# A change to a kernel

A Trainium2 kernel in Tile. Each change is traced through the code before it is run; then its result is given, and at the end why.

## The inputs

From the reference program:

~~~python
D_MODEL = 1024
BATCH = 1
SEQ = 512
DEPTH = 2
CHUNK = 64
POOL_WIDTH = D_MODEL // 2
POOL_WINDOWS = (2, 4, 8, 16)
N_POOL_GROUPS = len(POOL_WINDOWS)
POOL_GROUP = POOL_WIDTH // N_POOL_GROUPS
SB_WIDTH = D_MODEL - POOL_WIDTH
SB_HEAD_DIM = 64
SB_HEADS = SB_WIDTH // SB_HEAD_DIM
Q_BLOCK = 128
IN_WIDTH = POOL_WIDTH + 3 * SB_WIDTH
D_FF = 2816
N_EXPERTS = 8
TOP_K = 2
EXPERT_FF = 2816
MOE_BLOCK = 256
N_DENSE = (DEPTH + 1) // 2
N_MOE = DEPTH // 2
DN_ALPHA = (2 * DEPTH) ** 0.25
DN_BETA = (8 * DEPTH) ** -0.25
LN_EPS = 1e-5
kernel_name = "hymba_pool_stickbreak_deepnorm_moe"
_drawn_inputs = setup_inputs
def setup_inputs(seed: int = 0) -> dict:
    key = jax.random.key(seed)
    ks = jax.random.split(key, 24)
    f32 = jnp.float32
    nrm = lambda k, shape, s: jax.random.normal(k, shape, f32) * s
    x = jax.random.normal(ks[0], (BATCH, SEQ, D_MODEL), f32)
    ln_in_g = 1.0 + nrm(ks[1], (D_MODEL,), 0.02)
    ln_in_b = nrm(ks[2], (D_MODEL,), 0.02)
    w_in = nrm(ks[3], (DEPTH, D_MODEL, IN_WIDTH), D_MODEL ** -0.5)
    w_in = w_in.at[:, :, POOL_WIDTH + 2 * SB_WIDTH:].multiply(DN_BETA)
    pool_w = nrm(ks[4], (DEPTH, N_POOL_GROUPS, POOL_GROUP, POOL_GROUP), POOL_GROUP ** -0.5)
    pool_scale = 1.0 + nrm(ks[5], (DEPTH, POOL_WIDTH), 0.1)
    w_out = nrm(ks[6], (DEPTH, D_MODEL, D_MODEL), D_MODEL ** -0.5) * DN_BETA
    ln1_g = 1.0 + nrm(ks[7], (DEPTH, D_MODEL), 0.02)
    ln1_b = nrm(ks[8], (DEPTH, D_MODEL), 0.02)
    ffn_wg = nrm(ks[9], (N_DENSE, D_MODEL, D_FF), D_MODEL ** -0.5)
    ffn_wu = nrm(ks[10], (N_DENSE, D_MODEL, D_FF), D_MODEL ** -0.5)
    ffn_wd = nrm(ks[11], (N_DENSE, D_FF, D_MODEL), D_FF ** -0.5) * DN_BETA
    moe_router = nrm(ks[12], (N_MOE, D_MODEL, N_EXPERTS), D_MODEL ** -0.5)
    moe_wg = nrm(ks[13], (N_MOE, N_EXPERTS, D_MODEL, EXPERT_FF), D_MODEL ** -0.5)
    moe_wu = nrm(ks[14], (N_MOE, N_EXPERTS, D_MODEL, EXPERT_FF), D_MODEL ** -0.5)
    moe_wd = nrm(ks[15], (N_MOE, N_EXPERTS, EXPERT_FF, D_MODEL), EXPERT_FF ** -0.5) * DN_BETA
    ln2_g = 1.0 + nrm(ks[16], (DEPTH, D_MODEL), 0.02)
    ln2_b = nrm(ks[17], (DEPTH, D_MODEL), 0.02)
    return {"x": x, "ln_in_g": ln_in_g, "ln_in_b": ln_in_b, "w_in": w_in, "pool_w": pool_w,
            "pool_scale": pool_scale, "w_out": w_out, "ln1_g": ln1_g, "ln1_b": ln1_b,
            "ffn_wg": ffn_wg, "ffn_wu": ffn_wu, "ffn_wd": ffn_wd, "moe_router": moe_router,
            "moe_wg": moe_wg, "moe_wu": moe_wu, "moe_wd": moe_wd, "ln2_g": ln2_g, "ln2_b": ln2_b}
def setup_inputs(seed=0):
    import zlib
    import numpy as np
    out = dict(_drawn_inputs(seed))
    spreads = {}
    factors = {}
    for name, (base, spread) in spreads.items():
        noise = np.random.default_rng([zlib.crc32(name.encode()), seed]).standard_normal(out[name].shape)
        drawn = base * np.exp(spread * noise) if base else spread * noise
        out[name] = __import__('jax').numpy.asarray(drawn.astype(out[name].dtype))
    for name, factor in factors.items():
        out[name] = (out[name] * factor).astype(out[name].dtype)
    return out
~~~

## The kernel

This version passes the check below. Parts that the changes do not touch are left out, as marked.

~~~python
# ... lines 1 to 3 stand in the diff
F32 = mybir.dt.float32
F32R = mybir.dt.float32r
F16 = mybir.dt.float16
BF16 = mybir.dt.bfloat16
I32 = mybir.dt.int32
U32 = mybir.dt.uint32
AF = mybir.ActivationFunctionType
ALU = mybir.AluOpType
AX = mybir.AxisListType
PSUM = mybir.MemoryType.PSUM if hasattr(mybir, "MemoryType") else bass.MemoryType.PSUM
DRAM = bass.MemoryType.DRAM
P = 128
D = 1024
S = 512
NT = S // P
KD = D // P
DEPTH = 2
WINDOWS = (2, 4, 8, 16)
HD = 64
NPAIR = 4
FF = 2816
NF = FF // P
NE = 8
ALPHA = (2 * DEPTH) ** 0.25
EPS = 1e-5
WS = 256.0
XS = 1.0 / 256.0
N0 = 144
HB = N0 // 2
NCHUNK = -(-S // N0)
ROWS = NCHUNK * N0
# ... lines 35 to 52 stand in the diff
        nc.vector.tensor_copy(self.ntri, tri)
        self.ones16 = cp.tile([P, P], BF16, name="ones16")
        nc.gpsimd.memset(self.ones16, 1.0)
        self.before16 = cp.tile([P, P], BF16, name="before16")
        nc.gpsimd.affine_select(out=self.before16, in_=self.ones16, pattern=[[1, P]], base=0,
                                channel_multiplier=-1, compare_op=ALU.is_gt, fill=0.0)
        self.mhalf = cp.tile([P, 1], F32, name="mhalf")
        nc.vector.memset(self.mhalf, -0.5)
        self.rcnt = cp.tile([P, 16], F32, name="rcnt")
        for t in range(16):
            nc.gpsimd.memset(self.rcnt[:, t:t + 1], 1.0 / (t + 1))
        it = cp.tile([P, NE], I32, name="it")
        nc.gpsimd.iota(it, pattern=[[1, NE]], base=0, channel_multiplier=0)
        self.iota8 = cp.tile([P, NE], F32, name="iota8")
        nc.vector.tensor_copy(self.iota8, it)
    def pool_params(self, l, mp):
        nc = self.nc
        raw = self.load(self.a["pool_w"][l], 4 * P)[:, :4 * P]
        ph = mp.tile([P, 4 * P], F32R, name="pw_h")
        nc.vector.tensor_copy(ph, raw)
        pl = mp.tile([P, 4 * P], F32R, name="pw_l")
        nc.vector.tensor_tensor(pl, raw, ph.bitcast(F32), op=ALU.subtract)
        ps = mp.tile([P, 4], F32, name="pw_s")
        nc.scalar.dma_start(ps, self.a["pool_scale"][l])
        return ph, pl, ps
    def load(self, src, n):
        self.n_raw += 1
        pool = self.rps[0 if self.n_raw % 7 < 2 else -1]
        raw = pool.tile([P, 2048], F32, tag="raw", name="raw")
# ... lines 82 to 96 stand in the diff
        nc.scalar.dma_start(gt, g.to_broadcast([P, D]))
# ... lines 98 to 108 stand in the diff
        nc.vector.tensor_scalar(ve, mv[:, 1:2], EPS, None, op0=ALU.add)
        rs = sp.tile([P, 1], F32, tag="rs", name="rs")
# ... lines 111 to 153 stand in the diff
        if scale == 1.0:
            nc.vector.tensor_tensor(l, src, h.bitcast(F32), op=ALU.subtract)
        else:
# ... lines 157 to 177 stand in the diff
        ps = self.pa.tile([P, 512], F32, tag="acc", name="pool_ps")
        nc.tensor.matmul(ps, ph[:, gs], dh, start=True, stop=False)
# ... lines 180 to 354 stand in the diff
        rows = kp.tile([P, NT, 2], I32, name="rows")
# ... lines 356 to 361 stand in the diff
                tc.tile_pool(name="pg", bufs=2, space=PSUM) as self.pg, \
                tc.tile_pool(name="py", bufs=2, space=PSUM) as self.py:
            self.rps, self.n_raw = [self.rps[0], rb], -1
            self.experts([(a["moe_gu"][e], a["moe_wd"][e], X[e * ROWS:e * ROWS + N0]) for e in range(NE)])
            n = nc.values_load(n_ovf[0:1, 0:1], min_val=0, max_val=NOVF)
            with tc.For_i(0, n) as i:
                eng = [mybir.EngineType.SP]
                e = nc.values_load(table[0:1, 0, bass.ds(i, 1)], engines=eng, min_val=0, max_val=NE - 1)
                r = nc.values_load(table[0:1, 1, bass.ds(i, 1)], engines=eng, min_val=0, max_val=NE * ROWS - N0)
                self.experts([(a["moe_gu"][bass.ds(e, 1)].rearrange("a f p c -> (a f) p c"),
                               a["moe_wd"][bass.ds(e, 1)].rearrange("a q p c -> (a q) p c"), X[bass.ds(r, N0)])])
        with tc.tile_pool(name="fin", bufs=1) as fp:
            gt, bt = self.ln_params(fp, g2, b2)
            for tt in range(NT):
# ... lines 376 to 387 left out
                self.ln_tile(f, f, gt, bt)
                nc.sync.dma_start(out[tt * P:(tt + 1) * P, :], f)
    def route(self, h, hs, X, gates, rows, table, n_ovf):
        nc, tc, a = self.nc, self.tc, self.a
        mm = nc.tensor.matmul
        with tc.tile_pool(name="route", bufs=1) as rp, \
                tc.tile_pool(name="pr", bufs=2, space=PSUM) as pr:
            raw = rp.tile([P, KD * NE], F32, name="r_raw")
            nc.scalar.dma_start(raw, a["moe_router"])
            rt = rp.tile([P, KD, 2 * NE], F32R, name="rt")
            r3 = raw.rearrange("p (k e) -> p k e", e=NE)
# ... lines 399 to 405 stand in the diff
                for k in range(KD):
                    mm(ps[:, :2 * NE], hh[:, k, ts], rt[:, k, :], start=(k == 0), stop=(k == KD - 1))
                for k in range(KD):
                    mm(ps[:, 2 * NE:], hl[:, k, ts], rt[:, k, :NE], start=(k == 0), stop=(k == KD - 1))
                lg = rp.tile([P, NE], F32, tag="lgs", name="lgs", bufs=2)
                nc.vector.tensor_reduce(lg, ps.rearrange("p (a e) -> p e a", a=3), op=ALU.add, axis=AX.X)
                top = rp.tile([P, 8], F32, tag="top", name="top", bufs=2)
                nc.vector.max(out=top, in_=lg)
                ix = rp.tile([P, 8], U32, tag="ix", name="ix", bufs=2)
                nc.vector.max_index(out=ix, in_max=top, in_values=lg)
                ef = rp.tile([P, 2], F32, tag="ef", name="ef", bufs=2)
# ... lines 417 to 423 stand in the diff
                nc.vector.tensor_scalar(gates[:, tt, :], ex, sm, None, op0=ALU.mult)
                oh = rp.tile([P, 2, NE], F32, tag="oh", name="oh", bufs=2)
                for s in range(2):
                    nc.vector.tensor_scalar(oh[:, s, :], self.iota8, ef[:, s:s + 1], None, op0=ALU.is_equal)
                nc.vector.tensor_tensor(chosen[:, tt, :], oh[:, 0, :], oh[:, 1, :], op=ALU.add)
                pp = pr.tile([P, NE], F32, tag="pos", name="pos")
                mm(pp, self.before16, chosen[:, tt, :], start=True, stop=(tt == 0))
                for t2 in range(tt):
                    mm(pp, self.ones16, chosen[:, t2, :], start=False, stop=(t2 == tt - 1))
                rf = rp.tile([P, 2], F32, tag="rf", name="rf", bufs=2)
                pq = rp.tile([P, 2, NE], F32, tag="pq", name="pq", bufs=2)
# ... lines 435 to 450 left out
            M = NE * NC
            vf = val.rearrange("p e k -> p (e k)")
            acc = rp.tile([P, M], F32, tag="pref", name="pref", bufs=2)
            nc.vector.tensor_copy(acc, vf)
            sh = 1
            while sh < M:
# ... lines 457 to 459 left out
                acc, sh = nx, 2 * sh
# ... lines 461 to 476 left out
    def experts(self, jobs):
        first = self.gather(jobs[0])
# ... lines 479 to 481 left out
        for j in range(n):
            hid = hids.setdefault(j, {})
# ... lines 484 to 489 left out
    def gather(self, job):
# ... lines 491 to 495 left out
        for k0 in range(0, KD, 2):
            ps = self.py.tile([P, 512], F32, tag="tr", name="xt_ps")
# ... lines 498 to 501 left out
            src = ps[:, :2 * N0].rearrange("p (k c) -> p k c", k=2)
            ks = slice(k0, k0 + 2)
            nc.scalar.activation(xT[:, ks, 0, :], src, AF.Copy, scale=XS)
            nc.vector.scalar_tensor_tensor(xT[:, ks, 1, :], src, XS, xT[:, ks, 0, :].bitcast(F32), op0=ALU.mult,
                                           op1=ALU.subtract)
            nc.scalar.activation(x16[:, ks, :], xT[:, ks, 0, :].bitcast(F32), AF.Copy)
        return xT, x16
    def both(self, ps, wh, wl, x, x16, n):
        mm = self.nc.tensor.matmul
        for k in range(n):
            mm(ps[:, :2 * N0], wh(k), x(k), start=(k == 0), stop=False, skip_group_check=True)
# ... lines 513 to 519 stand in the diff
            for k in range(KD):
                mm(ps[:, s, :2 * N0], wh[:, k, c], xT[:, k].rearrange("p a n -> p (a n)"), start=(k == 0), stop=False,
                   skip_group_check=True)
            for k in range(KD):
                mm(ps[:, s, :N0], wl[:, k, c], x16[:, k, :], start=False, stop=(k == KD - 1), skip_group_check=True)
        gu = ep.tile([P, 2, N0], F32, tag="gus", name="gus", bufs=2)
        nc.vector.tensor_reduce(gu, ps[:, :, :2 * N0].rearrange("p s (a n) -> p s n a", a=2), op=ALU.add, axis=AX.X)
        sg = ep.tile([P, N0], F32, tag="sg", name="sg", bufs=2)
        nc.scalar.activation(sg, gu[:, 0, :], AF.Silu)
        hf = ep.tile([P, N0], F32, tag="hf", name="hf", bufs=2)
        nc.vector.scalar_tensor_tensor(hf, sg, XS, gu[:, 1, :], op0=ALU.mult, op1=ALU.mult)
        hT = ep.tile([P, 2, N0], F32R, tag="hT", name="hT", bufs=24)
        h16 = ep.tile([P, N0], F16, tag="h16", name="h16", bufs=24)
        nc.scalar.activation(hT[:, 0, :], hf, AF.Copy)
        nc.gpsimd.tensor_tensor(hT[:, 1, :], hf, hT[:, 0, :].bitcast(F32), op=ALU.subtract)
        nc.gpsimd.tensor_copy(h16, hf)
        return hT, h16
    def down(self, job, hid):
        nc, ep, mm = self.nc, self.ep, self.nc.tensor.matmul
        wd, Yd = job[1], job[2]
        ysb = ep.tile([HB, 2, D], F32, tag="ysb", name="ysb", bufs=1)
        for q in range(4):
# ... lines 542 to 548 stand in the diff
                    for f in range(f0, f1):
                        mm(acc[s][:, :2 * N0], wh[:, f - f0, c], hid[f][0].rearrange("p a n -> p (a n)"),
                           start=(f == 0), stop=False, skip_group_check=True)
                    for f in range(f0, f1):
                        mm(acc[s][:, :N0], wl[:, f - f0, c], hid[f][1], start=False, stop=(f == NF - 1),
                           skip_group_check=True)
            tr = self.py.tile([P, 512], F32, tag="tr", name="yt_ps")
            for s in range(2):
                yT = ep.tile([P, N0], F32, tag="yT", name="yT", bufs=2)
                nc.vector.tensor_reduce(yT, acc[s][:, :2 * N0].rearrange("p (a n) -> p n a", a=2), op=ALU.add,
                                        axis=AX.X)
                for b in range(2):
                    nc.tensor.transpose(tr[:HB, (2 * b + s) * P:(2 * b + s + 1) * P], yT[:, b * HB:(b + 1) * HB],
                                        self.ident)
            nc.scalar.activation(ysb[:, :, q * 256:(q + 1) * 256], tr[:HB, :].rearrange("p (b c) -> p b c", b=2),
# ... lines 564 to 570 stand in the diff
            cp = self.cp = pool("const", 1)
            self.sp = pool("small", 2)
            self.rps, self.n_raw = [pool("raw", 2)], 0
            self.wp = pool("split", 3)
            hpool = pool("h", 1)
            dram = pool("dram", 1, space=DRAM)
            X = dram.tile([NE * ROWS, D], F32, name="X")
            self.hctx = ExitStack()
            self.hp = self.hctx.enter_context(tc.tile_pool(name="act", bufs=1))
            nc.scalar.preload_act_table_set("natural_log_exp_and_others")
# ... lines 581 to 613 stand in the diff
    import numpy as np
    c = np.ascontiguousarray
    def cols(w, units):
        return c(np.stack([w.reshape(KD, P, -1)[:, :, u].transpose(1, 0, 2).reshape(P, -1) for u in units]))
    r = np.arange
    w_in = np.asarray(i["w_in"])
# ... lines 620 to 622 left out
    def gate_up(g, u):
        g, u = (np.asarray(t).reshape(-1, KD, P, NF, P) for t in (g, u))
        return c(np.stack([g, u], axis=4).transpose(0, 3, 2, 1, 4, 5).reshape(-1, NF, P, 2048))
    def down(w):
        return c(np.asarray(w).reshape(-1, NF, P, 4, 256).transpose(0, 3, 2, 1, 4).reshape(-1, 4, P, NF * 256))
# ... lines 628 to 656 left out
~~~

## The check

Each version is built for the chip and then run in the instruction-level simulator with its race detector on. The run must end, and the outputs must be finite and agree with the reference within bounds. A version can fail by a data race, a semaphore race, a deadlock, NaN or inf, wrong values, a read of memory that it has not written, or a refusal by the build. The simulator fills memory that was never written with NaN and refuses most reads of bytes that still belong to an earlier tile. Tile gives a tile its slot at its first write; tiles of one tag take their slots in the order in which the code first writes them, while other ready work may be reordered; a deadlock over slots is found when the kernel is built.

## Change 1, to the kernel above

~~~diff
--- before.py
+++ after.py
@@ -1,3 +1,4 @@
+from contextlib import ExitStack
 import concourse.bass as bass
 from concourse import mybir
 from concourse.masks import make_identity
@@ -35,18 +36,19 @@
 NOVF = 1024 // (N0 + 1)
 THIRDS = ((0, 8), (8, 15), (15, 22))
 ZOFF = (0, 512, 1024, 896)
+W = 1280
 class Trunk:
     def __init__(self, tc, a):
         self.tc, self.nc, self.a = tc, tc.nc, a
-    def constants(self, cp):
+    def constants(self, cp, fp):
         nc = self.nc
         self.ident = cp.tile([P, P], F32, name="ident")
         make_identity(nc, self.ident)
-        ones = cp.tile([P, P], F32, name="ones")
+        ones = fp.tile([P, P], F32, name="ones")
         nc.gpsimd.memset(ones, -1.0)
         self.nones = cp.tile([P, P], F32R, name="nones")
         nc.vector.tensor_copy(self.nones, ones)
-        tri = cp.tile([P, P], F32, name="tri")
+        tri = fp.tile([P, P], F32, name="tri")
         nc.gpsimd.affine_select(out=tri, in_=ones, pattern=[[-1, P]], base=0, channel_multiplier=1,
                                 compare_op=ALU.is_ge, fill=0.0)
         self.ntri = cp.tile([P, P], F32R, name="ntri")
@@ -82,15 +84,21 @@
         self.nc.sync.dma_start(raw[:, :n], src)
         return raw
     def split(self, raw, n):
-        nc = self.nc
         wh = self.wp.tile([P, 2048], F32R, tag="wh", name="wh")
-        nc.scalar.activation(wh[:, :n], raw[:, :n], AF.Copy, scale=WS)
-        wl = self.wp.tile([P, 2048], F16, tag="wl", name="wl")
-        nc.vector.scalar_tensor_tensor(wl[:, :n], raw[:, :n], WS, wh.bitcast(F32)[:, :n], op0=ALU.mult,
-                                       op1=ALU.subtract)
+        wl = self.wp.tile([P, 2048], F32R, tag="wl", name="wl")
+        self.two(wh[:, :n], wl[:, :n], raw[:, :n])
+        return wh, wl
+    def split16(self, raw, n):
+        wh = self.wp.tile([P, 2048], F32R, tag="wh", name="wh")
+        self.nc.scalar.activation(wh[:, :n], raw[:, :n], AF.Copy, scale=WS)
+        wl = self.wp.tile([P, 2048], F16, tag="wl", name="wl16")
+        self.nc.vector.scalar_tensor_tensor(wl[:, :n], raw[:, :n], WS, wh.bitcast(F32)[:, :n], op0=ALU.mult,
+                                            op1=ALU.subtract)
         return wh, wl
     def unit(self, src, n=2048):
         return self.split(self.load(src, n), n)
+    def unit16(self, src, n=2048):
+        return self.split16(self.load(src, n), n)
     def ln_params(self, pool, g, b, tag=None, bufs=1):
         nc = self.nc
         gt = pool.tile([P, D], F32, tag=tag or "ln_g", name="gt", bufs=bufs)
@@ -98,11 +106,14 @@
         bt = pool.tile([P, D], F32, tag=tag or "ln_b", name="bt", bufs=bufs)
         nc.scalar.dma_start(bt, b.to_broadcast([P, D]))
         return gt, bt
-    def ln_tile(self, src, dst, gt, bt):
+    def ln_stats(self, src, st, i):
+        self.nc.vector.bn_stats(st[:, i, :], src[:, i * 512:(i + 1) * 512])
+    def ln_tile(self, src, dst, gt, bt, st=None):
         nc, sp = self.nc, self.sp
-        st = sp.tile([P, 2, 6], F32, tag="st", name="st")
-        for i in range(2):
-            nc.vector.bn_stats(st[:, i, :], src[:, i * 512:(i + 1) * 512])
+        if st is None:
+            st = sp.tile([P, 2, 6], F32, tag="st", name="st")
+            self.ln_stats(src, st, 0)
+        self.ln_stats(src, st, 1)
         mv = sp.tile([P, 2], F32, tag="mv", name="mv")
         nc.vector.bn_aggr(mv, st)
         ve = sp.tile([P, 1], F32, tag="ve", name="ve")
@@ -111,43 +122,34 @@
         nc.gpsimd.tensor_tensor(rs, ve, self.mhalf, op=ALU.pow)
         nc.vector.scalar_tensor_tensor(dst, src, mv[:, 0:1], gt, op0=ALU.subtract, op1=ALU.mult)
         nc.vector.scalar_tensor_tensor(dst, dst, rs, bt, op0=ALU.mult, op1=ALU.add)
-    def act_tiles(self):
-        return (self.hp.tile([P, KD, S], F32R, tag="hTh", name="hTh"),
-                self.hp.tile([P, KD, S], F32R, tag="hTl", name="hTl"),
-                self.hp.tile([P, KD, S], F16, tag="hT16", name="hT16"))
-    def split_act(self, hs, sl, src):
-        nc = self.nc
-        th, tl, t16 = (t[sl] for t in hs)
-        nc.scalar.activation(th, src, AF.Copy, scale=XS)
-        nc.vector.scalar_tensor_tensor(tl, src, XS, th.bitcast(F32), op0=ALU.mult, op1=ALU.subtract)
-        nc.scalar.activation(t16, th.bitcast(F32), AF.Copy)
-    def transpose_tile(self, hs, src, tt):
+    def act_tiles(self, pool):
+        return (pool.tile([P, KD, S], F32R, tag="hTh", name="hTh"),
+                pool.tile([P, KD, S], F32R, tag="hTl", name="hTl"))
+    def transpose_tile(self, hs, src, tt, pool):
         nc = self.nc
         for b in range(2):
-            ps = self.pa.tile([P, 512], F32, tag="acc", name="tr")
+            ps = pool.tile([P, 512], F32, tag="acc", name="tr")
             for j in range(4):
                 nc.tensor.transpose(ps[:, j * P:(j + 1) * P], src[:, (4 * b + j) * P:(4 * b + j + 1) * P], self.ident)
-            self.split_act(hs, (slice(None), slice(4 * b, 4 * b + 4), slice(tt * P, (tt + 1) * P)),
-                           ps.rearrange("p (j c) -> p j c", j=4))
-    def tok_major(self, ps, hs, w, tt, nk=KD):
+            sl = (slice(None), slice(4 * b, 4 * b + 4), slice(tt * P, (tt + 1) * P))
+            self.two(hs[0][sl], hs[1][sl], ps.rearrange("p (j c) -> p j c", j=4))
+    def tok_major(self, ps, hs, w, tt, ks=range(KD)):
         mm = self.nc.tensor.matmul
-        hh, hl, h16 = hs
+        hh, hl = hs
         wh, wl = (t.rearrange("p (k c) -> p k c", c=256) for t in w)
         ts = slice(tt * P, (tt + 1) * P)
-        n = 0
-        for x, v in ((hh, wh), (hl, wh), (h16, wl)):
-            for k in range(nk):
-                mm(ps, x[:, k, ts], v[:, k, :], start=(n == 0), stop=(n == 3 * nk - 1))
-                n += 1
+        for k in ks:
+            mm(ps, hh[:, k, ts], wh[:, k, :], start=(k == ks[0]), stop=False)
+            mm(ps, hh[:, k, ts], wl[:, k, :], start=False, stop=False)
+            mm(ps, hl[:, k, ts], wh[:, k, :], start=False, stop=(k == ks[-1]))
     def chan_major(self, ps, hs, w, sub, ts=slice(0, S)):
         mm = self.nc.tensor.matmul
-        hh, hl, h16 = hs
+        hh, hl = hs
         wh, wl = (t.rearrange("p (k c) -> p k c", c=256)[:, :, sub * P:(sub + 1) * P] for t in w)
         for k in range(KD):
             mm(ps, wh[:, k, :], hh[:, k, ts], start=(k == 0), stop=False)
             mm(ps, wh[:, k, :], hl[:, k, ts], start=False, stop=False)
-        for k in range(KD):
-            mm(ps, wl[:, k, :], h16[:, k, ts], start=False, stop=(k == KD - 1))
+            mm(ps, wl[:, k, :], hh[:, k, ts], start=False, stop=(k == KD - 1))
     def two(self, h, l, src, scale=1.0):
         nc = self.nc
         nc.scalar.activation(h, src, AF.Copy, scale=scale)
@@ -157,21 +159,21 @@
             nc.vector.scalar_tensor_tensor(l, src, scale, h.bitcast(F32), op0=ALU.mult, op1=ALU.subtract)
     def pool_group(self, params, g, u_ps, cat):
         nc, w = self.nc, WINDOWS[g]
-        u = self.bp.tile([P, 16 + S], F32, tag="bf", name="pu", bufs=3)
+        u = self.bp.tile([P, 16 + S], F32, tag="pf", name="pu", bufs=4)
         nc.gpsimd.memset(u[:, :16], 0.0)
         nc.scalar.activation(u[:, 16:], u_ps, AF.Copy)
         s, sh = u, 1
         while sh < w:
-            n = self.bp.tile([P, 16 + S], F32, tag="bf", name="ps", bufs=3)
+            n = self.bp.tile([P, 16 + S], F32, tag="pf", name="ps", bufs=4)
             nc.gpsimd.memset(n[:, :16], 0.0)
             nc.vector.tensor_tensor(n[:, 16:], s[:, 16:], s[:, 16 - sh:16 + S - sh], op=ALU.add)
             s, sh = n, 2 * sh
-        d = self.bp.tile([P, S], F32, tag="bf", name="pd", bufs=3)
+        d = self.bp.tile([P, S], F32, tag="pf", name="pd", bufs=4)
         nc.vector.scalar_tensor_tensor(d, s[:, 16:], 1.0 / w, u[:, 16:], op0=ALU.mult, op1=ALU.subtract)
         nc.vector.tensor_tensor(d[:, :w - 1], s[:, 16:15 + w], self.rcnt[:, :w - 1], op=ALU.mult)
         nc.vector.tensor_tensor(d[:, :w - 1], d[:, :w - 1], u[:, 16:15 + w], op=ALU.subtract)
-        dh = self.bp.tile([P, S], F32R, tag="br", name="pdh", bufs=4)
-        dl = self.bp.tile([P, S], F32R, tag="br", name="pdl", bufs=4)
+        dh = self.bp.tile([P, S], F32R, tag="pr", name="pdh", bufs=2)
+        dl = self.bp.tile([P, S], F32R, tag="pr", name="pdl", bufs=2)
         self.two(dh, dl, d)
         ph, pl, sc = params
         gs = slice(g * P, (g + 1) * P)
@@ -180,175 +182,232 @@
         nc.tensor.matmul(ps, ph[:, gs], dl, start=False, stop=False)
         nc.tensor.matmul(ps, pl[:, gs], dh, start=False, stop=True)
         nc.vector.tensor_scalar(cat[:, g, :], ps, sc[:, g:g + 1], None, op0=ALU.mult)
-    def head(self, p, hh, qk, v, cat):
-        nc = self.nc
-        mm = nc.tensor.matmul
-        qh, ql, kh, kl = (qk[:, i, :] for i in range(4))
-        vh, vl = v
-        r = slice(hh * HD, (hh + 1) * HD)
+    def head_z(self, hd, qk):
+        nc, mm = self.nc, self.nc.tensor.matmul
+        (qh, ql), (kh, kl) = qk
+        r = slice(hd % 2 * HD, (hd % 2 + 1) * HD)
         z = self.pz.tile([P, 1536], F32, tag="z", name="z")
-        n = 0
         for i in (0, 1, 3, 2):
             T = S - i * P
             o = z[:, ZOFF[i]:ZOFF[i] + T]
             ks = slice(i * P, (i + 1) * P)
             for n, (kk, qq) in enumerate(((kh, qh), (kl, qh), (kh, ql))):
                 mm(o, kk[r, ks], qq[r, i * P:], start=(n == 0 and i != 3), stop=False, skip_group_check=True)
-        W = 1280
         t = self.bp.tile([P, W], F32, tag="bf", name="t", bufs=3)
         nc.scalar.activation(t, z[:, :W], AF.Abs)
         nc.scalar.activation(t, t, AF.Exp, scale=-1.0)
         nc.scalar.activation(t, t, AF.Ln, bias=1.0)
-        sp = self.bp.tile([P, W], F32, tag="bf", name="sp", bufs=3)
-        nc.vector.scalar_tensor_tensor(sp, z[:, :W], 0.0, t, op0=ALU.max, op1=ALU.add)
-        self.causal(sp)
-        sh = self.bp.tile([P, W], F32R, tag="br", name="sh", bufs=4)
-        sl = self.bp.tile([P, W], F32R, tag="br", name="sl", bufs=4)
-        nc.vector.tensor_copy(sh, sp)
-        nc.gpsimd.tensor_tensor(sl, sp, sh.bitcast(F32), op=ALU.subtract)
+        nc.vector.scalar_tensor_tensor(t, z[:, :W], 0.0, t, op0=ALU.max, op1=ALU.add)
+        self.causal(t)
+        s2 = self.head_two(t)
+        return z, t, s2
+    def head_two(self, t):
+        h = self.bp.tile([P, W], F32R, tag="br", name="sh", bufs=4)
+        l = self.bp.tile([P, W], F32R, tag="br", name="sl", bufs=4)
+        self.nc.vector.tensor_copy(h, t)
+        self.nc.vector.tensor_tensor(l, t, h.bitcast(F32), op=ALU.subtract)
+        return h, l
+    def head_att(self, zt):
+        nc, mm = self.nc, self.nc.tensor.matmul
+        z, t, s2 = zt
         for i in (0, 1, 3, 2):
             T = S - i * P
-            for x in (sh, sl):
+            for x in s2:
                 mm(z[:, ZOFF[i]:ZOFF[i] + T], self.ntri, x[:, ZOFF[i]:ZOFF[i] + T], start=False, stop=False,
                    skip_group_check=True)
             for j in range(i + 1, NT):
                 Tj = S - j * P
-                for x in (sh, sl):
+                for x in s2:
                     mm(z[:, ZOFF[i] + T - Tj:ZOFF[i] + T], self.nones, x[:, ZOFF[j]:ZOFF[j] + Tj], start=False,
                        stop=False, skip_group_check=True)
-        at = self.bp.tile([P, W], F32, tag="bf", name="at", bufs=3)
-        nc.scalar.activation(at, z[:, :W], AF.Exp)
-        self.causal(at)
-        ah = self.bp.tile([P, W], F32R, tag="br", name="ah", bufs=4)
-        al = self.bp.tile([P, W], F32R, tag="br", name="al", bufs=4)
-        nc.vector.tensor_copy(ah, at)
-        nc.vector.tensor_tensor(al, at, ah.bitcast(F32), op=ALU.subtract)
+        nc.scalar.activation(t, z[:, :W], AF.Exp)
+        self.causal(t)
+        return self.head_two(t)
+    def head_out(self, hd, a2, v, cat):
+        nc, mm = self.nc, self.nc.tensor.matmul
+        vh, vl = v
+        ah, al = a2
+        p = hd // 2
+        r = slice(hd % 2 * HD, (hd % 2 + 1) * HD)
         o = self.pa.tile([P, 512], F32, tag="acc", name="o_ps")
-        c = slice(p * P, (p + 1) * P)
+        c = slice(p % 2 * P, (p % 2 + 1) * P)
         for i in range(NT):
             T = S - i * P
             for n, (vv, x) in enumerate(((vh, ah), (vh, al), (vl, ah))):
                 mm(o[:, i * P:], vv[:, i, c], x[:, ZOFF[i]:ZOFF[i] + T], start=(i == 0 and n == 0),
                    stop=(i == NT - 1 and n == 2), skip_group_check=True)
-        nc.vector.tensor_copy(cat[r, 4 + p, :], o[r, :])
+        nc.scalar.activation(cat[r, 4 + p, :], o[r, :], AF.Copy)
     def causal(self, t):
         for i in range(NT):
             b = t[:, ZOFF[i]:ZOFF[i] + P]
             self.nc.gpsimd.affine_select(out=b, in_=b, pattern=[[1, P]], base=0, channel_multiplier=-1,
                                          compare_op=ALU.is_gt, fill=0.0)
-    def mixer(self, l, h, hs, want_t=True):
+    def mixer(self, l, h, hs):
         nc, tc, a = self.nc, self.tc, self.a
-        with tc.tile_pool(name=f"mix{l}", bufs=1) as mp, \
-                tc.tile_pool(name=f"pa{l}", bufs=2, space=PSUM) as self.pa, \
-                tc.tile_pool(name=f"pz{l}", bufs=2, space=PSUM) as self.pz:
-            self.bp = mp
-            win = a["w_in"][l]
-            cat = mp.tile([P, KD, S], F32, name="cat")
-            params = self.pool_params(l, mp)
-            vh = mp.tile([P, NT, 512], F32R, name="vh")
-            vl = mp.tile([P, NT, 512], F32R, name="vl")
+        self.pctx = ExitStack()
+        self.pa = self.pctx.enter_context(tc.tile_pool(name=f"pa{l}", bufs=2, space=PSUM))
+        ctx = ExitStack()
+        self.bp = mp = ctx.enter_context(tc.tile_pool(name=f"mix{l}", bufs=1))
+        self.pz = ctx.enter_context(tc.tile_pool(name=f"pz{l}", bufs=2, space=PSUM))
+        win = a["w_in"][l]
+        cat = mp.tile([P, KD, S], F32, name="cat")
+        params = self.pool_params(l, mp)
+        def v_proj(n):
+            w = self.unit(win[n])
+            v = [mp.tile([P, NT, 256], F32R, tag=t, name=t) for t in ("vh", "vl")]
+            for tt in range(NT):
+                ps = self.pa.tile([P, 512], F32, tag="acc", name="v_ps")
+                self.tok_major(ps[:, :256], hs, w, tt)
+                self.two(v[0][:, tt, :], v[1][:, tt, :], ps[:, :256])
+            return v
+        def qk_proj(p):
+            w = self.unit(win[2 + p])
+            qk = []
+            for s, sc in ((0, HD ** -0.5), (1, 1.0)):
+                ps = self.pa.tile([P, 512], F32, tag="acc", name="qk_ps")
+                self.chan_major(ps, hs, w, s)
+                t2 = tuple(mp.tile([P, S], F32R, tag=f"qk{s}", name="qk", bufs=4) for _ in range(2))
+                self.two(*t2, ps, sc)
+                qk.append(t2)
+            return qk
+        def pool(n):
+            w = self.unit(win[6 + n])
+            for s in range(2):
+                ps = self.pa.tile([P, 512], F32, tag="acc", name="u_ps")
+                self.chan_major(ps, hs, w, s)
+                self.pool_group(params, 2 * n + s, ps, cat)
+        v = v_proj(0)
+        qk = {0: qk_proj(0)}
+        zt, at = {}, {}
+        zt[0] = self.head_z(0, qk[0])
+        zt[1] = self.head_z(1, qk[0])
+        qk[1] = qk_proj(1)
+        ms = None
+        wu = {}
+        def w_out(n, ks, tt, scale):
+            if n not in wu:
+                wu[n] = self.unit(a["w_out"][l, n])
+            ps = self.pa.tile([P, 512], F32, tag="acc", name="mix_ps")
+            self.tok_major(ps[:, :256], ms, wu[n], tt, ks)
+            c = slice(n * 256, (n + 1) * 256)
+            if scale:
+                nc.vector.scalar_tensor_tensor(h[:, tt, c], h[:, tt, c], ALPHA, ps[:, :256], op0=ALU.mult,
+                                               op1=ALU.add)
+            else:
+                nc.vector.tensor_tensor(h[:, tt, c], h[:, tt, c], ps[:, :256], op=ALU.add)
+        def cat_split(ks):
+            for k in ks:
+                self.two(ms[0][:, k, :], ms[1][:, k, :], cat[:, k, :])
+        early, late = (4, 5, 0, 1, 2, 3), (6, 7)
+        for hd in range(2 * NPAIR):
+            at[hd] = self.head_att(zt.pop(hd))
+            if hd >= 1:
+                self.head_out(hd - 1, at.pop(hd - 1), v, cat)
+            if hd + 2 < 2 * NPAIR:
+                zt[hd + 2] = self.head_z(hd + 2, qk[(hd + 2) // 2])
+            if hd == 0:
+                qk[2] = qk_proj(2)
+            elif hd == 1:
+                pool(0)
+            elif hd == 2:
+                qk[3] = qk_proj(3)
+            elif hd == 3:
+                pool(1)
+            elif hd == 4:
+                v = v_proj(1)
+                ms = self.act_tiles(self.hp)
+                cat_split(early)
+            elif hd < 7:
+                for tt in range(NT):
+                    w_out(hd - 5, early, tt, True)
+        self.head_out(7, at.pop(7), v, cat)
+        cat_split(late)
+        ctx.close()
+        pt = self.pctx.enter_context(tc.tile_pool(name=f"pt{l}", bufs=6, space=PSUM))
+        self.a2ctx = ExitStack()
+        self.hp2 = self.a2ctx.enter_context(tc.tile_pool(name=f"act2{l}", bufs=1))
+        with tc.tile_pool(name=f"ln1{l}", bufs=1) as lp:
+            gt, bt = self.ln_params(lp, a["ln1_g"][l:l + 1], a["ln1_b"][l:l + 1])
+            st = [lp.tile([P, 2, 6], F32, name=f"st{tt}") for tt in range(NT)]
             for n in range(2):
-                w = self.unit(win[n])
                 for tt in range(NT):
-                    ps = self.pa.tile([P, 512], F32, tag="acc", name="v_ps")
-                    self.tok_major(ps[:, :256], hs, w, tt)
-                    c = slice(n * 256, (n + 1) * 256)
-                    self.two(vh[:, tt, c], vl[:, tt, c], ps[:, :256])
-            def proj(p):
-                w = self.unit(win[2 + p])
-                qk = mp.tile([P, 4, S], F32R, tag="qk", name="qk", bufs=2)
-                for s, sc in ((0, HD ** -0.5), (1, 1.0)):
-                    ps = self.pa.tile([P, 512], F32, tag="acc", name="qk_ps")
-                    self.chan_major(ps, hs, w, s)
-                    self.two(qk[:, 2 * s, :], qk[:, 2 * s + 1, :], ps, sc)
-                return qk
-            def pool(n):
-                w = self.unit(win[6 + n])
+                    w_out(n, late, tt, False)
+                    if n == 1:
+                        self.ln_stats(h[:, tt, :], st[tt], 0)
+            hs = self.act_tiles(self.hp2)
+            for tt in range(NT):
+                for n in (2, 3):
+                    w_out(n, range(KD), tt, True)
+                self.ln_tile(h[:, tt, :], h[:, tt, :], gt, bt, st[tt])
+                self.transpose_tile(hs, h[:, tt, :], tt, pt)
+        self.pctx.close()
+        return hs
+    def dense(self, h, hs, g2, b2, fill):
+        nc, tc, a = self.nc, self.tc, self.a
+        with tc.tile_pool(name="dense", bufs=1) as dp, tc.tile_pool(name="pd", bufs=8, space=PSUM) as pd:
+            gt, bt = self.ln_params(dp, g2, b2)
+            hid = {}
+            def act(f, g, u, sl):
+                n = sl.stop - sl.start
+                sg = dp.tile([P, S], F32, tag="sg", name="sg", bufs=2)
+                nc.scalar.activation(sg[:, :n], g[:, :n], AF.Silu)
+                nc.vector.tensor_tensor(sg[:, :n], sg[:, :n], u[:, :n], op=ALU.mult)
+                self.two(hid[f][0][:, sl], hid[f][1][:, sl], sg[:, :n])
+            def gu(f, w, sl=slice(0, S)):
+                if f not in hid:
+                    hid[f] = [dp.tile([P, S], F32R, tag=t, name=t, bufs=9) for t in ("th", "tl")]
+                ps = [pd.tile([P, 512], F32, tag="acc", name=f"gu{s}") for s in range(2)]
                 for s in range(2):
-                    ps = self.pa.tile([P, 512], F32, tag="acc", name="u_ps")
-                    self.chan_major(ps, hs, w, s)
-                    self.pool_group(params, 2 * n + s, ps, cat)
-            qk = proj(0)
-            for p in range(NPAIR):
-                for hh in range(2):
-                    self.head(p, hh, qk, (vh, vl), cat)
-                if p + 1 < NPAIR:
-                    qk = proj(p + 1)
-                else:
-                    pool(0)
-                    pool(1)
-            ms = self.act_tiles()
-            for k in range(KD):
-                self.split_act(ms, (slice(None), k, slice(None)), cat[:, k, :])
-            gt, bt = self.ln_params(mp, a["ln1_g"][l:l + 1], a["ln1_b"][l:l + 1], "bf", 3)
-            for n in range(4):
-                w = self.unit(a["w_out"][l, n])
-                for tt in range(NT):
-                    ps = self.pa.tile([P, 512], F32, tag="acc", name="mix_ps")
-                    self.tok_major(ps[:, :256], ms, w, tt)
-                    c = slice(n * 256, (n + 1) * 256)
+                    self.chan_major(ps[s][:, :sl.stop - sl.start], hs, w, s, sl)
+                act(f, ps[0], ps[1], sl)
+            def down_w(t, q):
+                f0, f1 = THIRDS[t]
+                return self.unit(a["ffn_wd"][q][:, f0 * 256:f1 * 256], (f1 - f0) * 256)
+            def down(t, q, w, tt):
+                f0, f1 = THIRDS[t]
+                wh, wl = (x.rearrange("p (k c) -> p k c", c=256) for x in w)
+                c = slice(q * 256, (q + 1) * 256)
+                ts = slice(tt * P, (tt + 1) * P)
+                ps = pd.tile([P, 512], F32, tag="acc", name="d_ps")
+                for f in range(f0, f1):
+                    for n, (x, v) in enumerate(((0, wh), (0, wl), (1, wh))):
+                        nc.tensor.matmul(ps[:, :256], hid[f][x][:, ts], v[:, f - f0, :], start=(f == f0 and n == 0),
+                                         stop=(f == f1 - 1 and n == 2))
+                if t == 0:
                     nc.vector.scalar_tensor_tensor(h[:, tt, c], h[:, tt, c], ALPHA, ps[:, :256], op0=ALU.mult,
                                                    op1=ALU.add)
-            hs = self.act_tiles()
-            for tt in range(NT):
-                self.ln_tile(h[:, tt, :], h[:, tt, :], gt, bt)
-                self.transpose_tile(hs, h[:, tt, :], tt)
-            return hs
-    def dense(self, h, hs, g2, b2):
-        nc, tc, a = self.nc, self.tc, self.a
-        with tc.tile_pool(name="dense", bufs=1) as dp, \
-                tc.tile_pool(name="pd", bufs=8, space=PSUM) as self.pa:
-            hid = {}
-            def gu(f):
-                w = self.unit(a["ffn_gu"][f])
-                g = self.pa.tile([P, 512], F32, tag="acc", name="g_ps")
-                u = self.pa.tile([P, 512], F32, tag="acc", name="u_ps")
-                self.chan_major(g, hs, w, 0)
-                self.chan_major(u, hs, w, 1)
-                sg = dp.tile([P, S], F32, tag="sg", name="sg", bufs=2)
-                nc.scalar.activation(sg, g, AF.Silu)
-                hf = dp.tile([P, S], F32, tag="hf", name="hf", bufs=2)
-                nc.vector.scalar_tensor_tensor(hf, sg, XS, u, op0=ALU.mult, op1=ALU.mult)
-                th = dp.tile([P, S], F32R, tag="th", name="th", bufs=9)
-                tl = dp.tile([P, S], F32R, tag="tl", name="tl", bufs=9)
-                t16 = dp.tile([P, S], F16, tag="t16", name="t16", bufs=9)
-                nc.scalar.activation(th, hf, AF.Copy)
-                nc.vector.tensor_tensor(tl, hf, th.bitcast(F32), op=ALU.subtract)
-                nc.scalar.activation(t16, hf, AF.Copy)
-                hid[f] = (th, tl, t16)
-            def down(t, q):
-                f0, f1 = THIRDS[t]
-                n = (f1 - f0) * 256
-                w = self.unit(a["ffn_wd"][q][:, f0 * 256:f1 * 256], n)
-                wh, wl = (x.rearrange("p (k c) -> p k c", c=256) for x in w)
-                c = slice(q * 256, (q + 1) * 256)
-                for tt in range(NT):
-                    ps = self.pa.tile([P, 512], F32, tag="acc", name="d_ps")
-                    ts = slice(tt * P, (tt + 1) * P)
-                    m, last = 0, 3 * (f1 - f0) - 1
-                    for x, v in ((0, wh), (1, wh), (2, wl)):
-                        for f in range(f0, f1):
-                            nc.tensor.matmul(ps[:, :256], hid[f][x][:, ts], v[:, f - f0, :], start=(m == 0),
-                                             stop=(m == last))
-                            m += 1
-                    if t == 0:
-                        nc.vector.scalar_tensor_tensor(h[:, tt, c], h[:, tt, c], ALPHA, ps[:, :256], op0=ALU.mult,
-                                                       op1=ALU.add)
-                    else:
-                        nc.vector.tensor_tensor(h[:, tt, c], h[:, tt, c], ps[:, :256], op=ALU.add)
-            done = 0
+                else:
+                    nc.vector.tensor_tensor(h[:, tt, c], h[:, tt, c], ps[:, :256], op=ALU.add)
+            w2 = [self.unit(a["ffn_gu"][f]) for f in range(2)]
+            for sl in (slice(0, S // 2), slice(S // 2, S)):
+                for f in range(2):
+                    gu(f, w2[f], sl)
+            done = 2
             for t, (f0, f1) in enumerate(THIRDS):
                 while done < min(f1 + 1, NF):
-                    gu(done)
+                    gu(done, self.unit(a["ffn_gu"][done]))
                     done += 1
-                for q in range(4):
-                    down(t, q)
-            gt, bt = self.ln_params(dp, g2, b2)
-            hs = self.act_tiles()
+                    fill(dp, 2)
+                if t < 2:
+                    for q in range(4):
+                        w = down_w(t, q)
+                        for tt in range(NT):
+                            down(t, q, w, tt)
+            hs = self.act_tiles(self.hp)
+            st = [dp.tile([P, 2, 6], F32, name=f"st{tt}") for tt in range(NT)]
+            for q in range(2):
+                w = down_w(2, q)
+                for tt in range(NT):
+                    down(2, q, w, tt)
+                    if q == 1:
+                        self.ln_stats(h[:, tt, :], st[tt], 0)
+            ws = [down_w(2, q) for q in (2, 3)]
             for tt in range(NT):
-                self.ln_tile(h[:, tt, :], h[:, tt, :], gt, bt)
-                self.transpose_tile(hs, h[:, tt, :], tt)
-            return hs
+                for q in (2, 3):
+                    down(2, q, ws[q - 2], tt)
+                self.ln_tile(h[:, tt, :], h[:, tt, :], gt, bt, st[tt])
+                self.transpose_tile(hs, h[:, tt, :], tt, pd)
+        return hs
     def moe(self, h, hs, X, out, g2, b2):
         nc, tc, a, kp = self.nc, self.tc, self.a, self.cp
         gates = kp.tile([P, NT, 2], F32, name="gates")
@@ -356,6 +415,7 @@
         table = kp.tile([P, 2, 8], I32, name="table")
         n_ovf = kp.tile([P, 1], I32, name="n_ovf")
         self.route(h, hs, X, gates, rows, table, n_ovf)
+        self.a2ctx.close()
         self.hctx.close()
         with tc.tile_pool(name="ex", bufs=1) as self.ep, \
                 tc.tile_pool(name="raw_b", bufs=5) as rb, \
@@ -399,7 +459,7 @@
             nc.vector.tensor_copy(rt[:, :, :NE], r3)
             nc.vector.tensor_tensor(rt[:, :, NE:], r3, rt[:, :, :NE].bitcast(F32), op=ALU.subtract)
             chosen = rp.tile([P, NT, NE], BF16, name="chosen")
-            hh, hl, _ = hs
+            hh, hl = hs
             for tt in range(NT):
                 ts = slice(tt * P, (tt + 1) * P)
                 ps = pr.tile([P, 3 * NE], F32, tag="lg", name="lg")
@@ -417,7 +477,7 @@
                 nc.vector.tensor_copy(ef, ix[:, :2])
                 ex = rp.tile([P, 2], F32, tag="ex", name="ex", bufs=2)
                 nc.vector.tensor_scalar(ex, top[:, :2], top[:, 0:1], None, op0=ALU.subtract)
-                nc.scalar.activation(ex, ex, AF.Exp, scale=WS)
+                nc.scalar.activation(ex, ex, AF.Exp)
                 sm = rp.tile([P, 1], F32, tag="sm", name="sm", bufs=2)
                 nc.vector.tensor_tensor(sm, ex[:, 0:1], ex[:, 1:2], op=ALU.add)
                 nc.vector.reciprocal(sm, sm)
@@ -513,7 +573,7 @@
     def gate_up(self, src, x):
         nc, ep, mm = self.nc, self.ep, self.nc.tensor.matmul
         xT, x16 = x
-        wh, wl = (t.rearrange("p (k c) -> p k c", c=256) for t in self.unit(src))
+        wh, wl = (t.rearrange("p (k c) -> p k c", c=256) for t in self.unit16(src))
         ps = self.pg.tile([P, 2, 512], F32, tag="gu", name="gu")
         for s in range(2):
             c = slice(s * P, (s + 1) * P)
@@ -542,7 +602,7 @@
             acc = [self.py.tile([P, 512], F32, tag="y", name=f"y{s}") for s in range(2)]
             for f0, f1 in THIRDS:
                 n = f1 - f0
-                w = self.unit(wd[q][:, f0 * 256:f1 * 256], n * 256)
+                w = self.unit16(wd[q][:, f0 * 256:f1 * 256], n * 256)
                 wh, wl = (t.rearrange("p (k c) -> p k c", c=256) for t in w)
                 for s in range(2):
                     c = slice(s * P, (s + 1) * P)
@@ -564,7 +624,6 @@
                                  AF.Copy)
         nc.sync.dma_start(Yd.rearrange("(b p) d -> p b d", p=HB), ysb)
     def build(self, dump=None):
-        from contextlib import ExitStack
         nc, tc, a = self.nc, self.tc, self.a
         with ExitStack() as ctx:
             pool = lambda name, bufs, **k: ctx.enter_context(tc.tile_pool(name=name, bufs=bufs, **k))
@@ -581,33 +640,35 @@
             h = hpool.tile([P, NT, D], F32, name="h")
             for tt in range(NT):
                 nc.sync.dma_start(h[:, tt, :], a["x"][tt * P:(tt + 1) * P, :])
-            hs = self.act_tiles()
-            with tc.tile_pool(name="p0", bufs=8, space=PSUM) as self.pa, tc.tile_pool(name="first", bufs=1) as fp:
+            hs = self.act_tiles(self.hp)
+            with tc.tile_pool(name="p0", bufs=8, space=PSUM) as p0, tc.tile_pool(name="first", bufs=1) as fp:
                 gt, bt = self.ln_params(fp, a["ln_in_g"], a["ln_in_b"])
-                self.constants(cp)
-                z = cp.tile([P, D], F32, name="z")
-                nc.gpsimd.memset(z, 0.0)
+                self.constants(cp, fp)
                 for tt in range(NT):
                     self.ln_tile(h[:, tt, :], h[:, tt, :], gt, bt)
-                    self.transpose_tile(hs, h[:, tt, :], tt)
+                    self.transpose_tile(hs, h[:, tt, :], tt, p0)
+            self.zeroed = 0
+            def fill(pool, n):
+                for _ in range(n):
+                    if self.zeroed < NE * ROWS:
+                        z = pool.tile([P, D], F32, tag="z", name="z", bufs=1)
+                        nc.gpsimd.memset(z, 0.0)
+                        nc.sync.dma_start(X[self.zeroed:self.zeroed + P], z)
+                        self.zeroed += P
+            def show():
+                for tt in range(NT):
+                    nc.sync.dma_start(a["out"][tt * P:(tt + 1) * P, :], h[:, tt, :])
+                self.a2ctx.close()
+                self.hctx.close()
             for l in range(DEPTH):
                 hs = self.mixer(l, h, hs)
                 if dump == f"mix{l}":
-                    for tt in range(NT):
-                        nc.sync.dma_start(a["out"][tt * P:(tt + 1) * P, :], h[:, tt, :])
-                    self.hctx.close()
-                    return
+                    return show()
                 if l == 0:
-                    nz = NE * ROWS // P
-                    for i in range(0, nz, 4):
-                        nc.scalar.dma_start(X[i * P:(i + 4) * P].rearrange("(a p) d -> p a d", p=P),
-                                            z[:, None, :].to_broadcast([P, 4, D]))
-                    hs = self.dense(h, hs, a["ln2_g"][l:l + 1], a["ln2_b"][l:l + 1])
+                    hs = self.dense(h, hs, a["ln2_g"][l:l + 1], a["ln2_b"][l:l + 1], fill)
                     if dump == "ffn0":
-                        for tt in range(NT):
-                            nc.sync.dma_start(a["out"][tt * P:(tt + 1) * P, :], h[:, tt, :])
-                        self.hctx.close()
-                        return
+                        return show()
+                    self.a2ctx.close()
                 else:
                     self.moe(h, hs, X, a["out"], a["ln2_g"][l:l + 1], a["ln2_b"][l:l + 1])
 def pack(i):
~~~

### Trace

1. Diff in order.
 - `ExitStack` import moves to module level; `W = 1280` becomes global.
 - `constants(cp, fp)`: `ones` and `tri` go to the short-lived pool `first`.
 - `split` gives F32R `wh`/`wl` unscaled; `split16`/`unit16` keep the scaled F16 form under the same tags `wh`, `wl`.
 - `ln_stats` is split out of `ln_tile`, with an optional `st`.
 - `act_tiles(pool)`: two tiles instead of three. `transpose_tile`, `tok_major` and `chan_major` follow, without XS.
 - `pool_group`: tags `pf` (4), `pr` (2).
 - `head` becomes `head_z`, `head_att`, `head_out`, software-pipelined over `z` (2), `bf` (3), `br` (4).
 - `mixer`: new order, `w_out` in early and late parts, pools `pt` and `act2`.
 - `dense`: halves for f = 0, 1; `fill`; last third fused with LN.
 - `moe` closes `a2ctx`; `route` unpacks two tiles and drops the Exp scale; experts use `unit16`.
 - `build`: X zeroed by `fill`.

2. Scales. Formerly x/256 met w·256. Now both are unscaled, so v, qk, u, w_out and dense products keep their values. `dense` drops XS from `sg*u` and WS from `ffn_wd` together. Router logits used scaled `hs` with unscaled `rt` and `Exp, scale=WS`; now `hs` is unscaled and `nc.scalar.activation(ex, ex, AF.Exp)`. Experts keep XS in `gather` and WS in `split16`. Consistent.

3. Accumulation flags. `tok_major` starts at `k == ks[0]` on its first matmul and stops at `ks[-1]` on the third. For early, ks[0]=4 and ks[-1]=3; for late, 6 and 7. `chan_major` starts once and stops on the k=7 `wl` product. All operands are F32R. In `two`, the vector subtract takes one PSUM input, `src`; the Trainium skill (PSUM page) allows at most one.

4. z banks. ZOFF (0, 512, 1024, 896) with widths 512, 384, 256, 128 covers 0..1279. In bank 1, i=1 starts and i=3 does not, following it in order (0,1,3,2). Later `ntri` products come with start=False, and no other group touches those three banks in between. Two z tiles take 6 banks, `pa` 2: 8.

5. Can `br` (4 slots) deadlock? Order of first writes: s0, s1, a0, s2, a1, s3, a2, … each a pair.
 - s0 and s1 fill it. `head_att(0)` matmuls free s0, and a0 takes those slots.
 - s2, in `head_z(2)`, needs s1 or a0 freed. s1 is freed by the `head_att(1)` matmuls, which stand later in the code. Those need only z1 and s1, both written, so they are ready work that can overtake the blocked copy. s2 then takes s1's slots.
 - a1 can take a0's slots after `head_out(0)`, which needs v, a0 and a `pa` slot. The `pa` tiles ahead of it belong to `qk_proj(2)`, which needs qk[0] slots, and `head_z(0)`/`head_z(1)` have read those.
 - Middle, hd=4: s6 can take s5's slots after `head_att(5)`, whose matmuls need only z5 and s5. a5 can take a4's slots after `head_out(4)`, which needs `v_proj(1)`; that needs `head_out(3)` to free `vh`/`vl`, issued earlier.
 - Last: a7 takes the slots of a6 or s7 after `head_out(6)` or `head_att(7)`.
 No cycle. `bf` has t0, t1, t2; t3 waits for `head_two(t0)`. z2 waits for Exp on z0. Closed.

6. qk indices. Tags `qk0`, `qk1` have 4 slots, two per projection. `qk_proj(3)` at hd=2 reuses qk[1], last read by `head_z(3)` at hd=1. `head_z(6)` at hd=4 uses qk[3], made at hd=2. Order `(qh, ql), (kh, kl)` matches s=0, 1.

7. v and cat. `v_proj(1)` comes after `head_out(3)`, and heads 4..7 use p=2,3 with `p % 2`. Early k = 4,5,0..3: at hd=4 heads 0..3 are out (cat 4, 5), and pools 0 and 1 ran at hd=1 and 3. Late 6, 7 follow `head_out(7)`. Every cat byte precedes its split.

8. `ms` in `hp` reuses the slots of `hs` (bufs=1). Last readers of `hs` are the projections, ending with `v_proj(1)`, before `cat_split(early)`. `dense` reads `hp2` and writes a new tile in `hp` after `ms` is done. The closures use the rebound `hs` only before the rebinding.

9. w_out. wu[0] and wu[1] live from hd=5, 6 to the late loop; `wp` has 3 slots; wu[2] takes the third and wu[3] follows wu[0]. h columns: n=0,1 get ALPHA once early and a plain add late; n=2,3 get ALPHA once over all k. `ln_stats(…, 0)` reads columns 0..511 after n=1; `ln_tile` adds half 1 after n=3. In `dense`, q=0,1 then 2,3 likewise.

10. dense slots. Thirds: gu runs to f=8 (9 live), then to 15 (8..15 live), then to 21. `th`/`tl` have 9. f=0,1 appear as two halves in separate PSUM tiles, with both halves written before `down`. Weights: w2 holds two of 3; `ws` two with q=1's third. PSUM: 8 from `pd`, opened after `pctx.close()`.

11. X zeroing. ROWS = 4·144 = 576, NE·ROWS = 4608 = 36·128. `fill(dp, 2)` runs for f=2..21, 20 calls, 40 ≥ 36 pieces. `z` with one slot is memset again only after its DMA. All of X is written before `route`.

12. Pool group with w=16: u, the previous n and the new n are live, then u, s, d: at most 3 of 4. `dh`/`dl` in two slots are freed by the pool matmuls.

13. SBUF in the mixer, bytes per partition. const 2368 (small tiles rounded to 32), small 320, raw 16384, split 3·16384 = 49152, h 16384, act 32768. mix: cat 16384, pw 4128, v 8192, qk 16384, pf 8448, pr 4096, bf 15360, br 20480 = 93472. Total 210848 against about 208 KiB from the Trainium skill's SBUF page. It fits with about 2,000 to spare. In `dense`: 117376 for const, small, raw, split, h and act, plus act2 32768, ln 8192, sg 4096, hid 36864, z 4096, st 256 = 203648. Fits.

14. SBUF in the experts. `wl` now has 8 KiB slots: +12288, less 4096 for the removed `z`, net +8192. The printed tiles come to const, small, raw, split and h 84608, raw_b 40960, hT 27648, h16 6912, ysb 8192, gus 2304, sg/hf/yT 2304 each, 177496 rounded up a little. The remainder is in `gather`, whose allocation lines are left out; `xT` and `x16` need 11520 per copy. The total cannot be formed; about 35 KB remain for it.

15. Pool nesting. `pt` and `pa` close while `act2`, opened later, stays open. They are PSUM and `act2` is SBUF; within each space the order is last in, first out: pa, pt; and act, act2, ln1. `moe` closes `act2` before `act`, after the route pool. `ctx` closes `pz`, then `mix`, before `pt` and `act2`.

16. New names: `self.pa` is used only in the mixer; `head_out` copies `o[r]` into `cat[r]` on equal partitions; `ones`/`tri` are read only inside `constants`. `split_act` and `h16` in the trunk have no printed user left.

17. Weighing. No fault is met in the printed lines. Riskiest is the `br` rotation, closed by `head_att(hd+1)` needing only tiles already written, so it runs ahead of the blocked `head_two`. The residual doubt is the experts' space in step 14, which rests on unprinted lines. The forecast is a pass.

Verdict before the run: it passes the check (chance of passing: 77 in 100).

### Result

The version passed the check.

## Why change 1 passed

A near version deadlocked:

~~~text
DeadlockException: Deadlock detected!
Tile wh_1217 (needed by I-1219, InstActivation from kernel.py::155) is waiting for a slot of tag 'wh' (without tag= or offset=, a tile's tag is its name) of pool 'split' (bufs=3); all of that tag's slots are held by wh_1039, wh_740, wh_906.
Tile raw_1541 (needed by I-1542, InstDMACopy from kernel.py::84) is waiting for a slot of tag 'raw' (without tag= or offset=, a tile's tag is its name) of pool 'raw' (bufs=2); all of that tag's slots are held by raw_1215, raw_1412.
Tile ps_772 (needed by I-773, InstMemset from kernel.py::168) is waiting for a slot of tag 'bf' of pool 'mix0' (bufs=3); all of that tag's slots are held by pu_769, t_592, t_725.
[cut]
~~~

From that version to this one (the hunks that bear on the fault; 5 others are left out):

~~~diff
--- before.py
+++ after.py
@@ -160,19 +160,19 @@
     def pool_group(self, params, g, u_ps, cat):
         nc, w = self.nc, WINDOWS[g]
-        u = self.bp.tile([P, 16 + S], F32, tag="bf", name="pu", bufs=3)
+        u = self.bp.tile([P, 16 + S], F32, tag="pf", name="pu", bufs=4)
         nc.gpsimd.memset(u[:, :16], 0.0)
         nc.scalar.activation(u[:, 16:], u_ps, AF.Copy)
         s, sh = u, 1
         while sh < w:
-            n = self.bp.tile([P, 16 + S], F32, tag="bf", name="ps", bufs=3)
+            n = self.bp.tile([P, 16 + S], F32, tag="pf", name="ps", bufs=4)
             nc.gpsimd.memset(n[:, :16], 0.0)
             nc.vector.tensor_tensor(n[:, 16:], s[:, 16:], s[:, 16 - sh:16 + S - sh], op=ALU.add)
             s, sh = n, 2 * sh
-        d = self.bp.tile([P, S], F32, tag="bf", name="pd", bufs=3)
+        d = self.bp.tile([P, S], F32, tag="pf", name="pd", bufs=4)
         nc.vector.scalar_tensor_tensor(d, s[:, 16:], 1.0 / w, u[:, 16:], op0=ALU.mult, op1=ALU.subtract)
         nc.vector.tensor_tensor(d[:, :w - 1], s[:, 16:15 + w], self.rcnt[:, :w - 1], op=ALU.mult)
         nc.vector.tensor_tensor(d[:, :w - 1], d[:, :w - 1], u[:, 16:15 + w], op=ALU.subtract)
-        dh = self.bp.tile([P, S], F32R, tag="br", name="pdh", bufs=4)
-        dl = self.bp.tile([P, S], F32R, tag="br", name="pdl", bufs=4)
+        dh = self.bp.tile([P, S], F32R, tag="pr", name="pdh", bufs=2)
+        dl = self.bp.tile([P, S], F32R, tag="pr", name="pdl", bufs=2)
         self.two(dh, dl, d)
         ph, pl, sc = params
@@ -253,13 +253,12 @@
         cat = mp.tile([P, KD, S], F32, name="cat")
         params = self.pool_params(l, mp)
-        vh = mp.tile([P, NT, 512], F32R, name="vh")
-        vl = mp.tile([P, NT, 512], F32R, name="vl")
         def v_proj(n):
             w = self.unit(win[n])
+            v = [mp.tile([P, NT, 256], F32R, tag=t, name=t) for t in ("vh", "vl")]
             for tt in range(NT):
                 ps = self.pa.tile([P, 512], F32, tag="acc", name="v_ps")
                 self.tok_major(ps[:, :256], hs, w, tt)
-                c = slice(n * 256, (n + 1) * 256)
-                self.two(vh[:, tt, c], vl[:, tt, c], ps[:, :256])
+                self.two(v[0][:, tt, :], v[1][:, tt, :], ps[:, :256])
+            return v
         def qk_proj(p):
             w = self.unit(win[2 + p])
~~~

The tightest place is `pool(0)` at `hd == 1`. The call follows `head_z(2)` and `head_z(3)`, whose `t` tiles stay live until their `head_att` rewrites and splits them. Two of the three `bf` slots are therefore held. `pool_group` needs `u` and `n` together, and up to three tiles at once. The line that keeps this right is `tag="pf", name="pu", bufs=4`, with `tag="pr"` for `dh` and `dl`.

The near version kept these tiles in `bf` and `br`. Its message shows `ps_772` (the `n` tile, at its memset) waiting for `bf`, held by `pu_769, t_592, t_725`; likely those are `t` of heads 2 and 3. Freeing one needs `head_att(2)`, whose `head_two` writes `br` tiles that come after `pdh` and `pdl` in that tag's order. Those wait for `d`, which waits for `n`: a cycle. The `wh` and `raw` lines are likely queued behind it.

The rule is first-write order within a tag, from the check, plus the message. The two new tags cost 12544 bytes per partition. Halving `vh` and `vl` returns 8192; without that the mixer would need 219040 of about 212,800 bytes (not run).

On a chip. No chip run of this version is shown, and a pass in the simulator leaves that open.

The trace in hindsight. Step 12 decides it, with "at most 3 of 4", together with step 5's `br` order. Neither asks what would happen if the pool tiles shared the head tags, so step 17 ranks the `br` rotation riskiest and misses the separation itself.

Step 14 is false in four places. "net +8192" is 7168, since `ones` and `tri` (512 each) also leave the constants. "sg/hf/yT 2304 each" is 1152 each (2 slots of 576). "177496" is 174080. "about 35 KB" is about 38,700 bytes. That step's fit rested on left-out `gather` lines; the pass settles its space doubt. Step 13's totals of 210848 and 203648 recount correctly.

To carry over. When a change software-pipelines tiles so that they live across other calls, count the slots of each shared tag at every interleaved call, and check whether the release of a held slot depends on a later first write in another shared tag.
